# A change to a kernel

A Trainium2 kernel in Tile for eight cores. Each change is traced through the code before it is run; then its result is given, and at the end why.

## The inputs

From the reference program:

~~~python
D_MODEL = 1024
BATCH = 1
SEQ = 512
DEPTH = 2
N_MIXERS = 2
N_RWKV_LAYERS = (DEPTH + 1) // 2
N_ATTN_LAYERS = DEPTH // 2
RWKV_HEAD_SIZE = 64
RWKV_HEADS = D_MODEL // RWKV_HEAD_SIZE
RWKV_DECAY_LORA = max(32, int(round(1.8 * D_MODEL ** 0.5 / 32)) * 32)
RWKV_AAA_LORA = max(32, int(round(1.8 * D_MODEL ** 0.5 / 32)) * 32)
RWKV_MV_LORA = max(32, int(round(1.3 * D_MODEL ** 0.5 / 32)) * 32)
RWKV_GATE_LORA = max(32, int(round(0.6 * D_MODEL ** 0.8 / 32)) * 32)
RWKV_LN_EPS = 64e-5
ATTN_HEAD_DIM = 64
ATTN_HEADS = D_MODEL // ATTN_HEAD_DIM
DILATION_PAIRS = ((128, 1), (512, 4), (2048, 16))
N_GROUPS = len(DILATION_PAIRS)
BAND_BLOCK = max(w // d for w, d in DILATION_PAIRS)
NUM_BUCKETS = 32
MAX_DISTANCE = max(w for w, _ in DILATION_PAIRS)
NEG_INF = -1e30
D_FF = -(-8 * D_MODEL // (3 * 256)) * 256
RMS_EPS = 1e-6
kernel_name = "hybrid_rwkv7_dilated_attn_trunk"
~~~

The reference program's inputs, by name, type and shape, before any split over the cores:

~~~text
x: bfloat16 [1, 512, 1024]
mix_norm: bfloat16 [2, 1024]
ffn_norm: bfloat16 [2, 1024]
ffn_w_in: bfloat16 [2, 1024, 5632]
ffn_w_out: bfloat16 [2, 2816, 1024]
rwkv_mu: bfloat16 [1, 6, 1024]
rwkv_w_rkv: bfloat16 [1, 3, 1024, 1024]
rwkv_w0: bfloat16 [1, 1024]
rwkv_w1: bfloat16 [1, 1024, 64]
rwkv_w2: bfloat16 [1, 64, 1024]
rwkv_a0: bfloat16 [1, 1024]
rwkv_a1: bfloat16 [1, 1024, 64]
rwkv_a2: bfloat16 [1, 64, 1024]
rwkv_v0: bfloat16 [0, 1024]
rwkv_v1: bfloat16 [0, 1024, 32]
rwkv_v2: bfloat16 [0, 32, 1024]
rwkv_g1: bfloat16 [1, 1024, 160]
rwkv_g2: bfloat16 [1, 160, 1024]
rwkv_k_k: bfloat16 [1, 1024]
rwkv_k_a: bfloat16 [1, 1024]
rwkv_r_k: bfloat16 [1, 1024]
rwkv_ln_w: bfloat16 [1, 1024]
rwkv_ln_b: bfloat16 [1, 1024]
rwkv_w_o: bfloat16 [1, 1024, 1024]
attn_w_qkv: bfloat16 [1, 1024, 9216]
attn_q_gain: bfloat16 [1, 3, 64]
attn_k_gain: bfloat16 [1, 3, 64]
attn_w_o: bfloat16 [1, 1024, 1024]
rel_bias: bfloat16 [32, 48]
~~~

## The kernel

This version passes the check below. Parts that the changes do not touch are left out, as marked.

~~~python
import math
import ml_dtypes
import numpy as np
import concourse.bass as bass
from concourse import mybir
from concourse.kernels.custom_comms import mesh
A8 = ("core_a", "core_b", "hbm")
RG = [list(range(8))]
BF = mybir.dt.bfloat16
F32 = mybir.dt.float32
HF = mybir.dt.float16
AF = mybir.ActivationFunctionType
OP = mybir.AluOpType
AX = mybir.AxisListType
NEG = -1e30
T = 512
AGP, AGR, A2A = "R p f -> S p R f", "R p f -> S (R p) f", "R p S f -> S p R f"
DUMP = None
def input_shard_spec():
    return {
        "ffn_w_out": (None, A8, None),
        "rwkv_w_rkv": (None, None, None, A8),
# ... lines 23 to 25 left out
        "rwkv_a2": (None, None, A8),
        "rwkv_g2": (None, None, A8),
        "rwkv_k_k": (None, A8),
        "rwkv_k_a": (None, A8),
        "rwkv_r_k": (None, A8),
        "rwkv_ln_w": (None, A8),
        "rwkv_ln_b": (None, A8),
        "rwkv_w_o": (None, None, A8),
        "attn_w_o": (None, None, A8),
    }
def _bucket(dist):
    dist = np.asarray(dist)
    f = np.log(np.maximum(dist, 1).astype(np.float32) / np.float32(16)) / np.float32(math.log(128.0)) * np.float32(16)
    large = np.minimum(16 + f.astype(np.int32), 31)
    return np.where(dist < 16, dist, large)
# ... lines 41 to 71 left out
def kernel(tc, ins, outs):
    nc = tc.nc
    V, S, G, PE = nc.vector, nc.scalar, nc.gpsimd, nc.tensor
    out = outs[0]
    pid = nc.sync.partition_id()
    vpid = V.partition_id()
    cm_np, oh_np, fm_np = _constants()
# ... lines 79 to 82 left out
    with (
        tc.sbuf_pool(name="sb", bufs=1) as sb,
        tc.psum_pool(name="pp", bufs=8) as pp,
        tc.tile_pool(name="dr", bufs=1, space=bass.MemoryType.DRAM) as dr,
        tc.manual_schedule(engines={mybir.EngineType.Activation, mybir.EngineType.PE, mybir.EngineType.DVE, mybir.EngineType.Pool}),
    ):
        cur = [sb]
        def tl(name, shape, dt=BF, tag=None, bufs=None, pool=None):
            return (pool or cur[0]).tile(shape, dt, name=name, tag=tag or name, bufs=bufs)
        phase = tc.sbuf_pool(name="pa", bufs=1)
        pa = phase.__enter__()
        def ps(name, shape=(128, 512), dt=F32):
            return pp.tile(list(shape), dt, name=name, tag="ps")
        def ld(t, src, eng=None):
            (eng or nc.sync).dma_start(out=t, in_=src)
        def dump(name, ap):
            if DUMP == name:
                n, w = ap.shape[0], ap.shape[1]
                d = tl("dump", [n, w])
                V.tensor_copy(out=d[:], in_=ap)
                nc.sync.dma_start(out=out[0, 0:n, 0:w], in_=d[:])
        def dump2(name, a, b):
            if DUMP == name:
                d = tl("dump", [128, 512])
                V.tensor_copy(out=d[:, 0:256], in_=a)
                V.tensor_copy(out=d[:, 256:512], in_=b)
                nc.sync.dma_start(out=out[0, 0:128, 0:512], in_=d[:])
        HS = [slice(0, 256), slice(256, 512)]
        def table(name):
            S.preload_act_table_set(name)
        LNEXP, TANH, SILU = "natural_log_exp_and_others", "exp_and_others", "silu_and_others"
# ... lines 114 to 116 left out
        idh = tl("idh", [128, 128], HF)
        x = ins["x"][0]
        xt = []
        for i in range(4):
            if i == 2:
                mu = tl("mu", [128, 6, 8], pool=pa)
                ld(mu[:], ins["rwkv_mu"][0].rearrange("a (p k) -> p a k", k=8))
                g0 = tl("g0", [128, 8])
                ld(g0[:], ins["mix_norm"][0].rearrange("(p k) -> p k", k=8))
            t = tl(f"xt{i}", [128, 1024], pool=pa)
            ld(t[:], x[128 * i:128 * i + 128, :])
            xt.append(t)
            if i == 0:
                ld(idh[:], id_d[:, :])
        cm = tl("cm", [128, 6 * 128 + 256])
        ident, rev, bones, center, o64, r1024 = [cm[:, 128 * i:128 * i + 128] for i in range(6)]
        su, iu, sl, i64 = [cm[:, 768 + 64 * i:832 + 64 * i] for i in range(4)]
        w1, a1, g1 = [tl(n, [128, 8, w], pool=pa) for n, w in (("w1", 64), ("a1", 64), ("g1", 160))]
        wr = tl("wr", [128, 3, 8, 128], pool=pa)
        def load_wr(i):
            ld(wr[:, i], ins["rwkv_w_rkv"][0, i].rearrange("(p k) n -> p k n", k=8))
        load_wr(1)
        for t, n in ((w1, "rwkv_w1"), (a1, "rwkv_a1"), (g1, "rwkv_g1")):
            ld(t[:], ins[n][0].rearrange("(p k) n -> p k n", k=8))
        load_wr(0)
        load_wr(2)
        def load_in(l):
            w = tl(f"wi{l}", [128, 2, 8, 352], pool=sb if l == 0 else None)
            for j in range(2):
                ld(w[:, j], ins["ffn_w_in"][l, :, bass.ds(pid * 352 + 2816 * j, 352)].rearrange("(k p) n -> p k n", p=128))
            return w
        def load_out(l):
            wo = tl(f"wfo{l}", [128, 3, 1024], pool=sb if l == 0 else None)
            for m in range(3):
                n = min(128, 352 - 128 * m)
                ld(wo[0:n, m], ins["ffn_w_out"][l, 128 * m:128 * m + n, :])
            return wo
        names = ("rwkv_w0", "rwkv_a0", "rwkv_k_k", "rwkv_k_a", "rwkv_r_k", "rwkv_ln_w", "rwkv_ln_b")
        vb = tl("vb", [128, 7])
        vf = tl("vecf", [128, 7], F32)
        vec = {n[5:]: vf[:, i:i + 1] for i, n in enumerate(names)}
        for i, n in enumerate(names):
            ld(vb[:, i:i + 1], ins[n][0].rearrange("(p o) -> p o", o=1))
        w2 = tl("w2", [64, 128], pool=pa)
        ld(w2[:], ins["rwkv_w2"][0])
        a2 = tl("a2", [64, 128], pool=pa)
        ld(a2[:], ins["rwkv_a2"][0])
        ld(cm[:], cm_d[:, :])
        gainf = tl("gainf", [128, 3, 8], F32)
        todo = []
        def chore(n):
            for _ in range(n):
                if todo:
                    w, gi, k = todo.pop(0)
                    V.tensor_scalar(out=w[:, :, k], in0=w[:, :, k], scalar1=gainf[:, gi, k:k + 1], scalar2=None, op0=OP.mult)
        def fold(w, gi, eng, ks=range(8)):
            for k in ks:
                eng.tensor_scalar(out=w[:, :, k], in0=w[:, :, k], scalar1=gainf[:, gi, k:k + 1], scalar2=None, op0=OP.mult)
        def const(name, val, dt=F32, shape=(128, 1)):
            t = tl(name, list(shape), dt)
            G.memset(t[:], val)
            return t
        eps6 = const("eps6", 1e-6)
        epsln = const("epsln", 64e-5)
        epskk = const("epskk", 9 * math.log(2.0))
        eps12 = const("eps12", 1e-12)
        one1 = const("one1", 1.0, BF)
        epsr = const("epsr", 1e-6 / 1024, BF, (8, 128))
        rm2 = const("rm2", 1.0, BF, (128, 512))
        G.memset(rm2[:].rearrange("p (c t) -> p c t", t=64)[:, :, 0:1], 0.0)
        cur[0] = pa
        def warm(n):
            scratch = ps("scratch")
            for _ in range(n):
                PE.matmul(scratch[:], rmask[:, 0:128], rmask[:], start=True, stop=True)
        def fill(n):
            scratch = ps("scratch", (128, 256))
            for _ in range(n):
                PE.matmul(scratch[:], rmask[:, 0:128], rmask[:, 0:256], start=True, stop=True)
        gm = tl("gm", [128, 6, 8], F32)
        G.tensor_tensor(out=gm[:], in0=mu[:], in1=g0[:].unsqueeze(1).to_broadcast([128, 6, 8]), op=OP.mult)
        gn = tl("gn", [128, 6, 8], F32)
        G.tensor_tensor(out=gn[:], in0=g0[:].unsqueeze(1).to_broadcast([128, 6, 8]), in1=gm[:], op=OP.subtract)
        g0b = tl("g0b", [128, 8, 64], HF)
        G.tensor_copy(out=g0b[:], in_=g0[:].unsqueeze(2).to_broadcast([128, 8, 64]))
        mub = [tl(f"mub{i}", [128, 8, 64], HF) for i in range(3)]
        for i in range(3):
            G.tensor_tensor(out=mub[i][:], in0=g0b[:], in1=mu[:, 3 + i].unsqueeze(2).to_broadcast([128, 8, 64]), op=OP.mult)
        warm(7)
        ssq = tl("ssq", [128, 4, 2], F32)
        ssqb = [tl(f"ssqb{i}", [128, 1], F32) for i in range(4)]
        rs0 = tl("rs0", [128, 4], F32)
        hT = tl("hT", [128, 8, 513], HF)
        G.memset(hT[:, :, 0:1], 0.0)
        junk = [tl(f"junk{i}", [128, 1024], BF) for i in range(2)]
        def sumsq(i):
            S.activation(out=junk[0][:, 0:512], in_=xt[i][:, 0:512], func=AF.Square, scale=1.0 / 32, accum_out=ssq[:, i, 0:1])
            V.scalar_tensor_tensor(out=junk[1][:, 0:512], in0=xt[i][:, 512:1024], scalar=1.0 / 1024, in1=xt[i][:, 512:1024], op0=OP.mult, op1=OP.mult, accum_out=ssqb[i][:])
            V.tensor_scalar(out=ssqb[i][:], in0=ssqb[i][:], scalar1=1e-6, scalar2=None, op0=OP.add)
        def scales(i):
            S.activation(out=rs0[:, i:i + 1], in_=ssq[:, i, 0:1], func=AF.Ln, bias=ssqb[i][:])
            S.activation(out=rs0[:, i:i + 1], in_=rs0[:, i:i + 1], func=AF.Exp, scale=-0.5)
        dgs, trps = [None] * 4, {}
        def diag(i):
            dgs[i] = tl(f"dg{i}", [128, 128], HF)
            V.tensor_scalar(out=dgs[i][:], in0=idh[:], scalar1=rs0[:, i:i + 1], scalar2=None, op0=OP.mult)
        def flip(i):
            for j in range(2):
                p = trps[i, j] = ps("trp", (128, 4, 128))
                for k in range(4):
                    PE.matmul(p[:, k], xt[i][:, 4 * j + k::8], dgs[i][:], start=True, stop=True)
        def land(i, j):
            o = hT[:, 4 * j:4 * j + 4, 1 + 128 * i:129 + 128 * i]
            if j == 0:
                S.activation(out=o, in_=trps[i, j][:], func=AF.Copy)
            else:
                V.tensor_copy(out=o, in_=trps[i, j][:])
        sumsq(0)
        scales(0)
        sumsq(1)
        diag(0)
        flip(0)
        scales(1)
        sumsq(2)
        diag(1)
        flip(1)
        land(0, 0)
        scales(2)
        land(0, 1)
        diag(2)
        flip(2)
        sumsq(3)
        land(1, 0)
        scales(3)
        land(1, 1)
        diag(3)
        flip(3)
        for i in (2, 3):
            land(i, 0)
            land(i, 1)
        wrs = [tl("wrm", [128, 3, 8, 128], HF), tl("wrn", [128, 3, 8, 128], HF)]
        def scale_k(i, eng, j, k):
            t, gg = wrs[1 - j], (gn, gm)[j]
            eng.tensor_scalar(out=t[:, i, k], in0=wr[:, i, k], scalar1=gg[:, i, k:k + 1], scalar2=None, op0=OP.mult)
        def scale_w(i, eng, which=(0, 1)):
            for j in which:
                t, gg = wrs[1 - j], (gn, gm)[j]
                for k in range(8):
                    if eng is S:
                        S.activation(out=t[:, i, k], in_=wr[:, i, k], func=AF.Copy, scale=gg[:, i, k:k + 1])
                    else:
                        eng.tensor_scalar(out=t[:, i, k], in0=wr[:, i, k], scalar1=gg[:, i, k:k + 1], scalar2=None, op0=OP.mult)
        scale_w(1, S, (0,))
        scale_w(1, G, (1,))
        table(TANH)
        ho = tl("ho", [128, 8, 65], HF)
        V.tensor_copy(out=ho[:], in_=hT[:, :, bass.ds(vpid * 64, 65)])
        xx = tl("xx", [128, 8, 64], HF)
        V.tensor_tensor(out=xx[:], in0=ho[:, :, 0:64], in1=ho[:, :, 1:65], op=OP.subtract)
        hog = tl("hog", [128, 8, 64], HF)
        V.tensor_tensor(out=hog[:], in0=ho[:, :, 1:65], in1=g0b[:], op=OP.mult)
        xm = []
        for i in range(3):
            t = tl(f"xm{i}", [128, 8, 64], HF)
            V.tensor_tensor(out=t[:], in0=xx[:], in1=mub[i][:], op=OP.mult)
            V.tensor_tensor(out=t[:], in0=t[:], in1=hog[:], op=OP.add)
            xm.append(t)
        def mix_part(p, i, ks, hooks={}):
            for k in ks:
                PE.matmul(p[:], wrs[k < 8][:, i, k % 8], hT[:, k % 8, (k < 8):512 + (k < 8)], start=(k == 0), stop=(k == 15))
                if k + 1 in hooks:
                    hooks[k + 1]()
        pl = [ps("pl", (128, 2, 64)) for _ in range(2)]
        def lora(parts):
            for o, n, t, w, c in ((0, 64, xm[0], w1, 0), (1, 64, xm[1], a1, 0), (2, 128, xm[2], g1, 0), (3, 32, xm[2], g1, 128))[parts]:
                for k in range(8):
                    PE.matmul(pl[o // 2][0:n, o % 2], w[:, k, c:c + n], t[:, k], start=(k == 0), stop=(k == 7))
        pk_ = ps("prkv")
        mix_part(pk_, 1, range(16), {8: lambda: lora(slice(0, 2))})
        V.tensor_copy(out=vf[:], in_=vb[:])
        hv = tl("hv", [128, 4], F32)
        V.tensor_scalar(out=hv[:, 0:1], in0=vec["w0"], scalar1=0.5, scalar2=None, op0=OP.mult)
        V.tensor_scalar(out=hv[:, 1:2], in0=vec["a0"], scalar1=0.5, scalar2=None, op0=OP.mult)
        V.tensor_scalar(out=hv[:, 2:3], in0=vec["k_a"], scalar1=0.5, scalar2=None, op0=OP.mult)
        V.tensor_scalar(out=hv[:, 3:4], in0=vec["k_a"], scalar1=-0.5, scalar2=1.0, op0=OP.mult, op1=OP.add)
        for k in range(8):
            scale_k(0, V, 0, k)
        hwa_s = tl("hwa_s", [64, 2, 64], HF)
        S.activation(out=hwa_s[:, 0], in_=pl[0][0:64, 0], func=AF.Tanh)
        S.activation(out=hwa_s[:, 1], in_=pl[0][0:64, 1], func=AF.Copy)
        sg = tl("sg", [128, 2, 64], F32)
        G.memset(sg[:], 0.0)
        hg_s = tl("hg_s", [128, 2, 64], HF)
        for k in range(6):
            scale_k(0, V, 1, k)
        hwa = tl("hwa", [64, 8, 2, 64], HF)
        hgx = tl("hgx", [128, 8, 2, 64], HF)
        hw, ha, hga, hgb = hwa[:, :, 0], hwa[:, :, 1], hgx[:, :, 0], hgx[0:32, :, 1]
        pat = "R p a f -> S p R a f"
        bh = tc.collective(replica_groups=RG, shared_outs=[hwa[:], hgx[:]], sems=2)
        cc = bh.__enter__()
        cc.wait_inc(cc.sems[0], cc.remote_dma_broadcast_einops(hwa[:], hwa_s[:], remote_sem=cc.sems[0], repeat=pat), acquire=[hwa[:]])
        ex = tl("ex", [128, 8, 66], BF)
        G.memset(ex[:, :, 0:2], 1.0)
        def copy_s(name, p):
            t = tl(name, [128, 512], HF)
            S.activation(out=t[:], in_=p[:], func=AF.Copy)
            return t
        k_ = copy_s("kf", pk_)
        kks = tl("kks", [128, 512], HF)
        V.tensor_scalar(out=kks[:], in0=k_[:], scalar1=vec["k_k"], scalar2=None, op0=OP.mult)
        sq = tl("sq", [128, 512], BF)
        V.tensor_tensor(out=sq[:], in0=kks[:], in1=kks[:], op=OP.mult)
        hk = {}
        def rates():
            pw = ps("pw")
            PE.matmul(pw[:].rearrange("p (r t) -> p r t", t=64), w2[:], hw, start=True, stop=True)
            pa_ = ps("pa")
            PE.matmul(pa_[:].rearrange("p (r t) -> p r t", t=64), a2[:], ha, start=True, stop=True)
            lora(slice(2, 4))
            tw = tl("tw", [128, 512], F32, tag="xt0")
            S.activation(out=tw[:], in_=pw[:], func=AF.Tanh, scale=0.5, bias=hv[:, 0:1])
            ta = tl("ta", [128, 512], HF)
            S.activation(out=sg[:, 0], in_=pl[1][:, 0], func=AF.Tanh, scale=0.5)
            S.activation(out=sg[0:32, 1], in_=pl[1][0:32, 1], func=AF.Tanh, scale=0.5)
            S.activation(out=ta[:], in_=pa_[:], func=AF.Tanh, scale=0.5, bias=hv[:, 1:2])
            hk["tw"], hk["ta"] = tw, ta
        def lengths():
            pk = ps("pk")
            PE.matmul(pk[:], bones, sq[:], start=True, stop=True)
            hk["pk"] = pk
        rates()
        tw, ta = hk["tw"], hk["ta"]
        table(LNEXP)
        c0 = 0.5 * math.exp(-0.5)
        ldc = tl("ldc", [128, 512], F32, tag="xt1")
        V.tensor_scalar(out=ldc[:], in0=tw[:], scalar1=-c0, scalar2=-c0, op0=OP.mult, op1=OP.add)
        V.tensor_scalar(out=hg_s[:], in0=sg[:], scalar1=0.5, scalar2=0.5, op0=OP.mult, op1=OP.add)
        cc.wait_inc(cc.sems[1], cc.remote_dma_broadcast_einops(hgx[:], hg_s[:], remote_sem=cc.sems[1], repeat=pat), acquire=[hgx[:]])
        bh.__exit__(None, None, None)
        scale_w(2, G)
        token = tl("token", [1, 8], HF)
        first = nc.sync.dma_start(out=token[:], in_=hgx[0:1, 0, 0, 0:8])
        cur[0] = sb
        with tc.issue_after(first.ins if hasattr(first, "ins") else first):
            gains = tl("gains", [128, 3, 8], pool=sb)
            for i, gsrc in enumerate((ins["ffn_norm"][0], ins["mix_norm"][1], ins["ffn_norm"][1])):
                ld(gains[:, i], gsrc.rearrange("(k p) -> p k", p=128))
            wi0 = load_in(0)
            g2a = tl("g2a", [128, 128], pool=pa)
            ld(g2a[:], ins["rwkv_g2"][0, 0:128])
            g2b = tl("g2b", [32, 128], pool=pa)
            ld(g2b[:], ins["rwkv_g2"][0, 128:160])
            xs = tl("xs", [128, 4, 128], pool=pa)
            ld(xs[:], x[:, bass.ds(pid * 128, 128)].rearrange("(i p) d -> p i d", p=128))
            wo0 = tl("wo0", [128, 8, 128], pool=sb)
            ld(wo0[:], ins["rwkv_w_o"][0].rearrange("(k p) n -> p k n", p=128))
            wq = tl("wq", [128, 9, 8, 128])
            for j in range(9):
                ld(wq[:, j], ins["attn_w_qkv"][0, :, bass.ds(pid * 128 + 1024 * j, 128)].rearrange("(k p) n -> p k n", p=128))
        cur[0] = pa
        for k in range(6, 8):
            scale_k(0, V, 1, k)
        pr_ = ps("prkv")
        mix_part(pr_, 0, range(16), {2: lengths})
        cum = tl("cum", [128, 512], F32, tag="xt2")
        V.tensor_tensor_scan(out=cum[:], data0=rm2[:], data1=ldc[:], initial=0.0, op0=OP.mult, op1=OP.add)
        rn = tl("rn", [128, 512], F32)
        V.tensor_scalar(out=rn[:], in0=hk["pk"][:], scalar1=1e-24, scalar2=None, op0=OP.max)
        rnb = tl("rnb", [128, 512], F32)
        S.activation(out=rnb[:], in_=rn[:], func=AF.Ln, scale=float(2 ** 18))
        S.activation(out=rnb[:], in_=rnb[:], func=AF.Exp, scale=-0.5, bias=epskk[:])
        def c3(t):
            return t[:].rearrange("p (c t) -> p c t", t=64)
        S.activation(out=ex[:, :, 2:66], in_=c3(cum), func=AF.Exp)
        e0, e1 = ex[:, :, 1:65], ex[:, :, 2:66]
        e2 = tl("e2", [128, 512], BF)
        S.activation(out=e2[:], in_=cum[:], func=AF.Exp, scale=-1.0)
        lamc = tl("lamc", [128, 8], F32)
        S.activation(out=lamc[:], in_=c3(cum)[:, :, 63], func=AF.Exp)
        r_ = copy_s("rf", pr_)
        pv0 = ps("prkv")
        vat = [0]
        def vstep(n):
            for k in range(vat[0], min(16, vat[0] + n)):
                PE.matmul(pv0[:], wrs[k < 8][:, 2, k % 8], hT[:, k % 8, (k < 8):512 + (k < 8)], start=(k == 0), stop=(k == 15))
            vat[0] += n
        vstep(2)
        kkn = tl("kkn", [128, 512], HF)
        V.tensor_tensor(out=kkn[:], in0=kks[:], in1=rnb[:], op=OP.mult)
        at = tl("at", [128, 512], BF)
        V.tensor_tensor(out=c3(at), in0=c3(kkn), in1=e0, op=OP.mult)
        av = tl("av", [128, 512], HF)
        V.tensor_scalar(out=av[:], in0=ta[:], scalar1=-0.5, scalar2=-0.5, op0=OP.mult, op1=OP.add)
        bv = tl("bv", [128, 512], HF)
        V.tensor_tensor(out=bv[:], in0=kkn[:], in1=av[:], op=OP.mult)
        bt = tl("bt", [128, 512], BF)
        V.tensor_tensor(out=bt[:], in0=bv[:], in1=e2[:], op=OP.mult)
        rk = tl("rk", [128, 512], HF)
        kco = tl("kco", [128, 512], HF)
        k2 = tl("k2", [128, 512], HF)
        kt = tl("kt", [128, 512], BF)
        rt = tl("rt", [128, 512], BF)
        def make_kt():
            V.tensor_scalar(out=kco[:], in0=ta[:], scalar1=hv[:, 2:3], scalar2=hv[:, 3:4], op0=OP.mult, op1=OP.add)
            V.tensor_tensor(out=k2[:], in0=k_[:], in1=kco[:], op=OP.mult)
            V.tensor_tensor(out=kt[:], in0=k2[:], in1=e2[:], op=OP.mult)
            G.tensor_scalar(out=rk[:], in0=k2[:], scalar1=vec["r_k"], scalar2=None, op0=OP.mult)
            G.tensor_tensor(out=rk[:], in0=rk[:], in1=r_[:], op=OP.mult)
            fold(wi0, 0, G, (2,))
        def make_rt():
            V.tensor_tensor(out=c3(rt), in0=c3(r_), in1=e1, op=OP.mult)
        G.tensor_copy(out=gainf[:], in_=gains[:])
        fold(wi0, 0, G, range(2))
        def hc(hf):
            for c in range(4 * hf, 4 * hf + 4):
                for h in range(2):
                    yield slice(64 * h, 64 * h + 64), slice(64 * c, 64 * c + 64), slice(64 * c - 256 * hf, 64 * c + 64 - 256 * hf)
        def quad(p, lhs, rhs, hf, ll=False, rl=False):
            for a, b, l in hc(hf):
                PE.matmul(p[a, l], lhs[a, l if ll else b], rhs[a, l if rl else b], start=True, stop=True)
        def v3(ap):
            return ap.rearrange("p (c t) -> p c t", t=64)
        def bc(mask, n=8):
            return mask.unsqueeze(1).to_broadcast([128, n, 64])
        def masked(name, hf, pairs, mask, dt=HF):
            p = ps("p" + name)
            for j, (lhs, rhs) in enumerate(pairs):
                quad(p[:, 256 * j:256 * j + 256], lhs, rhs, hf)
            n = 256 * len(pairs)
            t = tl(f"{name}{hf}", [128, n], BF)
            V.tensor_tensor(out=v3(t[:]), in0=v3(p[:, 0:n]), in1=bc(mask, n // 64), op=OP.mult)
            return t
        def tok(name, src, dt=BF):
            p = ps("p" + name)
            for hf in range(2):
                for a, b, l in hc(hf):
                    PE.matmul(p[a, b], src[a, b], ident[a, a], start=True, stop=True)
            t = tl(name, [128, 512], dt)
            S.activation(out=t[:], in_=p[:], func=AF.Copy)
            return t
        H2 = range(2)
        toks = {}
        toks["att"] = tok("att", at)
        vstep(3)
        toks["btt"] = tok("btt", bt)
        cp, cq, tT, akT = [0, 0], [0, 0], [0, 0], [0, 0]
        for hf in H2:
            cp[hf] = masked("pN", hf, ((at, bt),), sl)[:]
            cq[hf] = masked("qT", hf, ((bt, at),), su)[:]
        vstep(4)
        for hf in H2:
            t = tl(f"tT{hf}", [128, 256], HF)
            V.tensor_tensor(out=v3(t[:]), in0=v3(cq[hf]), in1=bc(i64, 4), op=OP.add)
            tT[hf] = t[:]
        rbk = [None, None]
        held = {}
        def power(lev, hf):
            n = 512 if lev < 4 else 256
            pp2 = ps("pp2")
            quad(pp2[:, 0:256], cq[hf], cp[hf], hf, True, True)
            if lev < 4:
                quad(pp2[:, 256:512], cp[hf], cq[hf], hf, True, True)
            t = tl(f"npq{hf}", [128, 512], HF, bufs=2)
            S.activation(out=t[:, 0:n], in_=pp2[:, 0:n], func=AF.Copy)
            cp[hf], cq[hf] = t[:, 0:256], t[:, 256:512]
        def absorb(hf):
            pt = ps("pt", (128, 256))
            quad(pt[:], cp[hf], tT[hf], hf, True, True)
            nt = tl(f"nt{hf}", [128, 256], HF, bufs=2)
            V.tensor_tensor(out=nt[:], in0=pt[:], in1=tT[hf], op=OP.add)
            tT[hf] = nt[:]
        for lev in range(5):
            for hf in H2:
                if lev > 0:
                    absorb(hf)
                power(lev, hf)
            if lev == 0:
                vstep(2)
                make_kt()
            if lev == 1:
                vstep(2)
                make_rt()
            if lev == 2:
                vstep(3)
                v_ = copy_s("vf", pv0)
                for f in H2:
                    akT[f] = masked("akT", f, ((kt, at),), su)[:]
            if lev == 3:
                toks["vt"] = tok("vt", v_, HF)
                rbk[0] = masked("rbk", 0, ((bt, rt), (kt, rt)), iu)
        zs = tl("zs", [128, 512], HF)
        pz = ps("pz")
        for hf in H2:
            quad(pz[:, HS[hf]], akT[hf], toks["vt"], hf, True, False)
        S.activation(out=zs[:], in_=pz[:], func=AF.Copy)
        absorb(0)
        att, vt, btt = [toks[n] for n in ("att", "vt", "btt")]
        ktt = tl("ktt", [128, 512])
        W, U0, MT, GT, pNn, py = [[None, None] for _ in range(6)]
        def part_w(hf, hook=None):
            pW = ps("pW", (128, 256))
            quad(pW[:], tT[hf], att, hf, True, False)
            W[hf] = tl(f"W{hf}", [128, 256], BF)
            S.activation(out=W[hf][:], in_=pW[:], func=AF.Copy)
            pU = ps("pU", (128, 256))
            quad(pU[:], tT[hf], zs, hf, True, False)
            if hook:
                hook()
            U0[hf] = tl(f"U0{hf}", [128, 256], HF)
            V.tensor_copy(out=U0[hf][:], in_=pU[:])
        def make_ktt():
            p = ps("pktt")
            for hf in H2:
                for a, b, l in hc(hf):
                    PE.matmul(p[a, b], kt[a, b], ident[a, a], start=True, stop=True)
            S.activation(out=ktt[:], in_=p[:], func=AF.Copy)
        def part_m(hf, hook=None):
            pM = ps("pM", (128, 256))
            quad(pM[:], W[hf], btt, hf, True, False)
            if hook:
                hook()
            MT[hf] = tl(f"MT{hf}", [128, 256], BF)
            V.tensor_tensor(out=v3(MT[hf][:]), in0=v3(pM[:]), in1=bc(i64, 4), op=OP.add)
            pNn[hf] = ps("pNn", (128, 256))
            for i, (a, b, l) in enumerate(hc(hf)):
                PE.matmul(pNn[hf][a, l], btt[a, b], U0[hf][a, l], start=(i < 2), stop=False, skip_group_check=True)
                PE.matmul(pNn[hf][a, l], ktt[a, b], vt[a, b], start=False, stop=True, skip_group_check=True)
        def part_g(hf, hook=None):
            pG = ps("pG", (128, 256))
            quad(pG[:], W[hf], rbk[hf], hf, True, True)
            if hook:
                hook()
            GT[hf] = tl(f"GT{hf}", [128, 256], HF)
            V.tensor_tensor(out=GT[hf][:], in0=pG[:], in1=rt[:, HS[hf]], op=OP.add)
            py[hf] = ps("py", (128, 256))
            for i, (a, b, l) in enumerate(hc(hf)):
                l2 = slice(l.start + 256, l.stop + 256)
                PE.matmul(py[hf][a, l], U0[hf][a, l], rbk[hf][a, l], start=(i < 2), stop=False, skip_group_check=True)
                PE.matmul(py[hf][a, l], vt[a, b], rbk[hf][a, l2], start=False, stop=True, skip_group_check=True)
        def bank(c):
            return c // 4, slice(64 * (c % 4), 64 * (c % 4) + 64)
        st = {}
        def advance(c):
            f, l = bank(c)
            if c > 0:
                for h in range(2):
                    a = slice(64 * h, 64 * h + 64)
                    PE.matmul(pNn[f][a, l], MT[f][a, l], st[c][a], start=False, stop=True, skip_group_check=True)
            s = tl(f"st{c}", [128, 64], HF)
            V.tensor_scalar(out=s[:], in0=pNn[f][:, l], scalar1=lamc[:, c:c + 1], scalar2=None, op0=OP.mult)
            st[c + 1] = s
        def readout(c):
            f, l = bank(c)
            for h in range(2):
                a = slice(64 * h, 64 * h + 64)
                PE.matmul(py[f][a, l], st[c][a], GT[f][a, l], start=False, stop=True, skip_group_check=True)
        gnt = {}
        def norm_a(hf):
            yb = tl("yb", [128, 256], HF, bufs=2)
            if hf == 0:
                S.activation(out=yb[:], in_=py[hf][:], func=AF.Copy)
            else:
                V.tensor_copy(out=yb[:], in_=py[hf][:])
            gnt[hf] = yb
        def norm_b(hf):
            pc = ps("pc", (128, 256))
            PE.matmul(pc[:], center, gnt[hf][:], start=True, stop=True)
            ysq = tl("ysq", [128, 256], BF, bufs=2)
            S.activation(out=ysq[:], in_=pc[:], func=AF.Square)
            gnt[hf] = (pc, ysq)
        def bonus():
            G.tensor_tensor(out=bg[:], in0=pbs[:], in1=v_[:], op=OP.mult)
            G.tensor_tensor(out=bg[:], in0=bg[:], in1=gate[:], op=OP.mult)
            G.tensor_tensor(out=bg[:], in0=bg[:], in1=gb[:], op=OP.add)
        def norm_c(hf):
            pc, ysq = gnt[hf]
            pv = ps("pv", (128, 256))
            PE.matmul(pv[:], o64, ysq[:], start=True, stop=True)
            yc = tl("yc", [128, 256], F32, bufs=2)
            V.tensor_tensor(out=yc[:], in0=pc[:], in1=gw[:, HS[hf]], op=OP.mult)
            rl = tl("rl", [128, 256], F32, bufs=2)
            S.activation(out=rl[:], in_=pv[:], func=AF.Ln, bias=epsln[:])
            S.activation(out=rl[:], in_=rl[:], func=AF.Exp, scale=-0.5)
            gnt[hf] = (yc, rl)
        def norm_d(hf):
            pc, rl = gnt[hf]
            yn = tl("yn", [128, 256], F32, bufs=2)
            V.tensor_tensor(out=yn[:], in0=pc[:], in1=rl[:], op=OP.mult)
            yo = tl(f"yo{hf}", [128, 256], HF)
            V.tensor_tensor(out=yo[:], in0=yn[:], in1=bg[:, HS[hf]], op=OP.add)
            return yo
        def block(outs, n):
            return tc.collective(replica_groups=RG, shared_outs=outs, sems=n)
        def send(cc, i, *pairs):
            inc = 0
            for dst, src, pat in pairs:
                kw = {"rearrange": pat} if pat == A2A else {"repeat": pat}
                inc += cc.remote_dma_broadcast_einops(dst, src, remote_sem=cc.sems[i], **kw)
            return cc, i, inc, [d for d, _, _ in pairs]
        def recv(sent):
            cc, i, inc, outs = sent
            cc.wait_inc(cc.sems[i], inc, acquire=outs)
        def big(name):
            return tl(name, [128, 8, 256], HF, pool=sb)
        last = {}
        def mix_out(name, hf, ga, w, res):
            p = ps("pgp", (128, 256))
            for k in range(8):
                PE.matmul(p[:], w[:, k], ga[:, k], start=(k == 0), stop=(k == 7))
            t = tl(f"xr{name}{hf}", [128, 256], HF, pool=sb)
            V.tensor_tensor(out=t[:], in0=p[:], in1=res, op=OP.add)
            return t
        def square(xr):
            s2 = tl("s2", [128, 256], BF, bufs=2, pool=sb)
            S.activation(out=s2[:], in_=xr[:], func=AF.Square)
            return s2
        def sumrow(s2):
            p = ps("pss", (1, 256))
            PE.matmul(p[:], one1[:], s2[:], start=True, stop=True)
            row = tl("row", [1, 256], BF, bufs=2, pool=sb)
            V.tensor_copy(out=row[:], in_=p[:])
            return row
        def rstd(hf, sp):
            pr = ps("prs", (128, 256))
            PE.matmul(pr[:], r1024[0:8], sp[:], start=True, stop=True)
            rs = tl(f"rs{hf}", [128, 256], F32)
            S.activation(out=rs[:], in_=pr[:], func=AF.Ln, bias=eps6[:])
            S.activation(out=rs[:], in_=rs[:], func=AF.Exp, scale=-0.5)
            return rs
        def gu_mm(m, hg, w, hook=None):
            n = min(128, 352 - 128 * m)
            p = ps("pf", (128, 2, 256))
            for j in range(2):
                for k in range(8):
                    PE.matmul(p[0:n, j], w[:, j, k, 128 * m:128 * m + n], hg[:, k], start=(k == 0), stop=(k == 7))
                if j == 0 and hook:
                    hook()
            return p
        def gu_ev(m, p, rs):
            n = min(128, 352 - 128 * m)
            gu = tl("gu", [128, 2, 256], HF, bufs=3)
            V.tensor_tensor(out=gu[0:n], in0=p[0:n], in1=rs[0:n].unsqueeze(1).to_broadcast([n, 2, 256]), op=OP.mult)
            return gu
        def act(hf, m, gu):
            n = min(128, 352 - 128 * m)
            s_ = tl("silu", [128, 256], HF, bufs=3)
            S.activation(out=s_[0:n], in_=gu[0:n, 0], func=AF.Silu)
            a = tl(f"act{hf}{m}", [128, 256], HF)
            last["act"] = V.tensor_tensor(out=a[0:n], in0=s_[0:n], in1=gu[0:n, 1], op=OP.mult)
            return a, n
        def gate_up(hf, m, hg, rs, w):
            return act(hf, m, gu_ev(m, gu_mm(m, hg, w), rs))
        def evac(i, o, p):
            if i % 2 == 0:
                S.activation(out=o, in_=p, func=AF.Copy)
            else:
                V.tensor_copy(out=o, in_=p)
        def ffn_out(hf, acts, wo, hook=None):
            snd = big(f"ga{hf}")
            for e in range(4):
                p = ps("pfo", (128, 2, 256))
                for d in range(2):
                    c = 128 * (2 * e + d)
                    for m, (a, n) in enumerate(acts):
                        PE.matmul(p[:, d], wo[0:n, m, c:c + 128], a[0:n], start=(m == 0), stop=(m == 2))
                evac(e, snd[:, 2 * e:2 * e + 2], p[:])
                if e == 1 and hook:
                    hook()
            return snd
        def ffn_sum(name, hf, rcv, res):
            p = ps("pfs", (128, 256))
            for k in range(8):
                PE.matmul(p[:], ident, rcv[:, k], start=(k == 0), stop=(k == 7))
            t = tl(f"xf{name}{hf}", [128, 256], HF)
            V.tensor_tensor(out=t[:], in0=p[:], in1=res[:], op=OP.add)
            return t
        yo, ga = [0, 0], [big(f"ga{hf}") for hf in H2]
        hg, sp = [big(f"hg{hf}") for hf in H2], [tl(f"sp{hf}", [8, 256], pool=sb) for hf in H2]
        bw = block([t[:] for t in ga + hg + sp], 6)
        cc = bw.__enter__()
# ... lines 698 to 701 left out
        pg = ps("pg")
        PE.matmul(pg[:].rearrange("p (r t) -> p r t", t=64), g2a[:], hga, start=True, stop=False)
        PE.matmul(pg[:].rearrange("p (r t) -> p r t", t=64), g2b[:], hgb, start=False, stop=True)
        part_w(0, lambda: absorb(1))
        make_ktt()
# ... lines 707 to 716 left out
        bonus()
        fold(wi0, 0, G, range(3, 7))
        advance(1)
        part_m(1, lambda: advance(2))
        prb = ps("prbk")
        rbk[1] = tl("rbk1", [128, 512], BF)
        def rbk1(j, lhs):
            c = slice(256 * j, 256 * j + 256)
            quad(prb[:, c], lhs, rt, 1)
            V.tensor_tensor(out=v3(rbk[1][:, c]), in0=v3(prb[:, c]), in1=bc(iu, 4), op=OP.mult)
# ... lines 727 to 748 left out
        yo[1] = norm_d(1)
        fold(wi0, 0, V, (7,))
        px = ps("px", (128, 512))
        for i in range(4):
            PE.matmul(px[:, 128 * i:128 * i + 128], xs[:, i], ident, start=True, stop=True)
        x0 = tl("x0", [128, 512], HF, pool=sb)
        S.activation(out=x0[:], in_=px[:], func=AF.Copy)
        g1_ = send(cc, 1, (ga[1][:], yo[1][:], AGP))
# ... lines 757 to 760 left out
        def rowsum(cc, i, hf, sp):
            late[hf] = send(cc, i, (sp[hf][:], sumrow(s2[hf])[:], AGR))
        x1[0] = mix_out("a", 0, ga[0], wo0, x0[:, HS[0]])
        h0_ = send(cc, 2, (hg[0][:], x1[0][:], AGP))
        s2[0] = square(x1[0])
        fill(6)
        rowsum(cc, 3, 0, sp)
        recv(g1_)
        x1[1] = mix_out("a", 1, ga[1], wo0, x0[:, HS[1]])
        h1_ = send(cc, 4, (hg[1][:], x1[1][:], AGP))
        s2[1] = square(x1[1])
        fill(2)
        recv(h0_)
        g00 = gu_mm(0, hg[0], wi0, lambda: rowsum(cc, 5, 1, sp))
        recv(late[0])
        recv(h1_)
# ... lines 777 to 779 left out
        phase = tc.sbuf_pool(name="pb", bufs=1)
        cur[0] = phase.__enter__()
        token1 = tl("token1", [1, 8])
        go = nc.sync.dma_start(out=token1[:], in_=sp[1][0:1, 0:8])
        with tc.issue_after(go.ins if hasattr(go, "ins") else go):
            ffw0 = wi0, load_out(0)
            oh = tl("oh", [33, 3, 512])
            ld(oh[:], oh_d[:, :, :])
            fm = tl("fm", [128, 516], F32)
            ld(fm[:], fm_d[:, :])
            tb = tl("tb", [33, 3, 2])
            G.memset(tb[32:33], 1.0)
            ld(tb[0:32], ins["rel_bias"].rearrange("b (g x) -> b g x", g=3)[:, :, bass.ds(pid * 2, 2)])
            qkg = tl("qkg", [128, 6])
            for h in range(2):
                ld(qkg[64 * h:64 * h + 64, 0:3], ins["attn_q_gain"][0].rearrange("g e -> e g"))
                ld(qkg[64 * h:64 * h + 64, 3:6], ins["attn_k_gain"][0].rearrange("g e -> e g"))
            qkgf = tl("qkgf", [128, 6], F32)
        G.tensor_scalar(out=qkgf[:, 0:3], in0=qkg[:, 0:3], scalar1=0.125, scalar2=None, op0=OP.mult)
        G.tensor_copy(out=qkgf[:, 3:6], in_=qkg[:, 3:6])
        todo += [(wq, 1, k) for k in range(8)]
        def second(rs, sp):
            rs[1] = rstd(1, sp[1])
            table(SILU)
# ... lines 804 to 818 left out
        tvd = dr.tile([2, 3, 512], BF, name="tvd")
        tvs = tl("tvs", [66, 512], pool=sb)
        p = ps("tvp", (66, 512))
        for g in range(3):
            PE.matmul(p[32 * g:32 * g + 2], tb[:, g], oh[:, g], start=True, stop=True)
        for g in range(3):
            S.activation(out=tvs[32 * g:32 * g + 2], in_=p[32 * g:32 * g + 2], func=AF.Copy)
            ld(tvd[:, g], tvs[32 * g:32 * g + 2])
        biasr = tl("biasr", [128, 2, 512], pool=sb)
        bias = tl("bias", [128, 2, 512], pool=sb)
        for h in range(2):
            for g, (o, n) in enumerate(((0, 256), (256, 128), (384, 128))):
                v = tvd[h:h + 1, g, :]
                ld(biasr[:, h, o:o + n], bass.AP(v.tensor, v.offset, [[1, 128], [1, n]]))
        acts[1].append(gate_up(1, 1, hg[1], rs[1], ffw0[0]))
        chore(2)
# ... lines 835 to 844 left out
        def finish_a():
            x2[1] = ffn_sum("a", 1, rcv[1], x1[1])
            late["h"] = send(cc, 4, (hg2[1][:], x2[1][:], AGP))
            s2[1] = square(x2[1])
        wo1 = tl("wo1", [128, 8, 128])
        def finish_b():
            rowsum(cc, 5, 1, sp2)
            recv(late["h"])
            recv(late[1])
            bf.__exit__(None, None, None)
            token2 = tl("token2", [1, 8])
            go = nc.sync.dma_start(out=token2[:], in_=sp2[1][0:1, 0:8])
            with tc.issue_after(go.ins if hasattr(go, "ins") else go):
                late["ffw1"] = load_in(1), load_out(1)
                ld(wo1[:], ins["attn_w_o"][0].rearrange("(k p) n -> p k n", p=128))
        qk = [[tl(f"qk{g}{c}", [128, 512], HF) for c in range(2)] for g in range(3)]
        vv = [tl(f"vg{g}", [128, 4, 128], HF) for g in range(3)]
# ... lines 862 to 866 left out
        def qk_a(hf, g):
            p = ps("pqk", (128, 2, 256))
            for c in range(2):
                for k in range(8):
                    PE.matmul(p[:, c], wq[:, 3 * g + c, k], hg2[hf][:, k], start=(k == 0), stop=(k == 7))
            s1 = tl("s1", [128, 2, 256], BF, bufs=2)
            S.activation(out=s1[:], in_=p[:], func=AF.Square)
            held[hf, g] = (p, s1)
        def qk_b(hf, g):
            p, s1 = held[hf, g]
            p2 = ps("pqs", (128, 2, 256))
            for c in range(2):
                PE.matmul(p2[:, c], o64, s1[:, c], start=True, stop=False)
                PE.matmul(p2[:, c], epsr[:], sp2[hf][:], start=False, stop=True)
            l1 = tl("l1", [128, 2, 256], F32, bufs=2)
            S.activation(out=l1[:], in_=p2[:], func=AF.Ln, bias=eps12[:])
            S.activation(out=l1[:], in_=l1[:], func=AF.Exp, scale=-0.5)
            for c in range(2):
                V.scalar_tensor_tensor(out=qk[g][c][:, HS[hf]], in0=p[:, c], scalar=qkgf[:, 3 * c + g:3 * c + g + 1], in1=l1[:, c], op0=OP.mult, op1=OP.mult)
        def rcols(hf):
            prc = ps("prc", (128, 2))
            for b in range(2):
                PE.matmul(prc[:, b:b + 1], sp2[hf][:, 128 * b:128 * b + 128], r1024[0:8, 0:1], start=True, stop=True)
            o = rcol[:, 0, 2 * hf:2 * hf + 2]
            S.activation(out=o, in_=prc[:], func=AF.Ln, bias=eps6[:])
            S.activation(out=o, in_=o, func=AF.Exp, scale=-0.5)
        def class_rcols():
            prc = ps("prc", (128, 4))
            for hf in H2:
                for r in range(4):
                    PE.matmul(prc[64 * hf:64 * hf + 64, r:r + 1], sp2[hf][:, r::4], r1024[0:8, 0:1], start=True, stop=True)
            o = rcol[:, 1]
            S.activation(out=o, in_=prc[:], func=AF.Ln, bias=eps6[:])
            S.activation(out=o, in_=o, func=AF.Exp, scale=-0.5)
        def proj_v0(hf):
            p = ps("pvv", (128, 2, 128))
            for b in range(2):
                for k in range(8):
                    PE.matmul(p[:, b], hg2[hf][:, k, 128 * b:128 * b + 128], wq[:, 2, k], start=(k == 0), stop=(k == 7))
            V.tensor_tensor(out=vv[0][:, 2 * hf:2 * hf + 2], in0=p[:], in1=rcol[:, 0, 2 * hf:2 * hf + 2].unsqueeze(2).to_broadcast([128, 2, 128]), op=OP.mult)
        def proj_vc(g, part):
            if part == 0:
                held["v"] = ps("pvv", (128, 4, 128))
            p = held["v", g] = held["v"]
            for r in (2 * part, 2 * part + 1):
                for k in range(8):
                    for hf in H2:
                        PE.matmul(p[64 * hf:64 * hf + 64, r], hg2[hf][:, k, r::4], wq[:, 3 * g + 2, k], start=(k == 0), stop=(k == 7))
        def scale_vc(g):
            p = held["v", g]
            V.tensor_tensor(out=vv[g][:], in0=p[:], in1=rcol[:, 1].unsqueeze(2).to_broadcast([128, 4, 128]), op=OP.mult)
        def flip_bias():
            for h in range(2):
                p = ps("pbi")
                PE.matmul(p[:], rev, biasr[:, h], start=True, stop=True)
                V.tensor_copy(out=bias[:, h], in_=p[:])
        def logits(s, h, e):
            a = slice(64 * h, 64 * h + 64)
            p = ps("plg")
            x_ = tl("plgb", [128, 512], F32, bufs=3)
            lo = 128 if (s == 0 and e == 0) else 0
            for j in range(2):
                b = 2 * e + j
                o = 256 * j
                z = lo if j == 0 else 0
                if s == 0:
                    PE.matmul(p[:, o + z:o + 256], qk[0][0][a, 128 * b:128 * b + 128], qk[0][1][a, 128 * b - 128 + z:128 * b + 128], start=True, stop=True)
                else:
                    for g in range(2):
                        PE.matmul(p[:, o + 128 * g:o + 128 * g + 128], qk[1 + g][0][a, b::4], qk[1 + g][1][a, b::4], start=True, stop=True)
            for j in range(2):
                z = lo if j == 0 else 0
                o = 256 * j
                V.tensor_tensor_reduce(
                    out=x_[:, o + z:o + 256], in0=p[:, o + z:o + 256], in1=bias[:, h, 256 * s + z:256 * s + 256],
                    scale=-1.0, scalar=-NEG, op0=OP.add, op1=OP.min, accum_out=stat[:, 2 * s, 0, h, 2 * e + j:2 * e + j + 1],
                )
            return x_, lo
        def expo(s, h, e, p, lo):
            x_ = tl("pexp", [128, 512], HF, bufs=3)
            for j in range(2):
                z = 256 * j + (lo if j == 0 else 0)
                S.activation(out=x_[:, z:256 * j + 256], in_=p[:, z:256 * j + 256], func=AF.Exp, scale=-1.0, bias=stat[:, 2 * s, 0, h, 2 * e + j:2 * e + j + 1], accum_out=stat[:, 2 * s, 1, h, 2 * e + j:2 * e + j + 1])
            return x_, lo
        def turn(s, h, e, x_, lo):
            pt_ = ps("ptr", (128, 512), HF)
            for j in range(lo // 128, 4):
                PE.transpose(pt_[:, 128 * j:128 * j + 128], x_[:, 128 * j:128 * j + 128], idh[:])
            return pt_, lo
        def keep(i, s, h, e, pt_, lo):
            V.tensor_copy(out=pT[:, s, h, e, lo:512], in_=pt_[:, lo:512])
        U = [(0, 0, 0), (0, 1, 0), (0, 0, 1), (0, 1, 1), (1, 0, 0), (1, 1, 0), (1, 0, 1), (1, 1, 1)]
        L = {}
        def lg(*ii):
            for i in ii:
                L[i] = logits(*U[i])
        def ex(*ii):
            for i in ii:
                L[i] = expo(*U[i], *L[i])
        def tr(*ii):
            for i in ii:
                L[i] = turn(*U[i], *L[i])
        def kp(*ii):
            for i in ii:
                keep(i, *U[i], *L[i])
# ... lines 972 to 983 left out
        def pv_near():
            for h in range(2):
                hh = slice(64 * h, 64 * h + 64)
                for b in range(4):
                    o = po[b // 2][hh, 0, 128 * (b % 2):128 * (b % 2) + 128]
                    q = pT[:, 0, h, b // 2, 256 * (b % 2):256 * (b % 2) + 256]
                    if b > 0:
                        PE.matmul(o, vv[0][:, b - 1, hh], q[:, 0:128], start=True, stop=False)
                    PE.matmul(o, vv[0][:, b, hh], q[:, 128:256], start=(b == 0), stop=True)
        def pv_far(e):
            for h in range(2):
                hh = slice(64 * h, 64 * h + 64)
                for r in (2 * e, 2 * e + 1):
                    q = pT[:, 1, h, e, 256 * (r % 2):256 * (r % 2) + 256]
                    for hf in H2:
                        o = po[hf][hh, 1, r::4]
                        PE.matmul(o, vv[1][:, r, hh], q[:, 64 * hf:64 * hf + 64], start=True, stop=False)
                        PE.matmul(o, vv[2][:, r, hh], q[:, 128 + 64 * hf:192 + 64 * hf], start=False, stop=True)
# ... lines 1002 to 1064 left out
        V.tensor_copy(out=stat[:, 1].rearrange("p a b c -> p (a b) c"), in_=prm[0][:])
        pv_far(0)
        pv_far(1)
        M = tl("M", [128, 2, 4], F32)
        V.tensor_tensor(out=M[:], in0=stat[:, 0, 0], in1=stat[:, 1, 0], op=OP.min)
        ww = tl("ww", [128, 2, 2, 4], F32)
        V.tensor_tensor(out=ww[:].rearrange("p a b c -> p a (b c)"), in0=M[:].rearrange("p b c -> p (b c)").unsqueeze(1).to_broadcast([128, 2, 8]), in1=stat[:, 0:2, 0].rearrange("p a b c -> p a (b c)"), op=OP.subtract)
# ... lines 1072 to 1076 left out
        V.tensor_tensor(out=zz[:], in0=ww[:], in1=stat[:, 0:2, 1], op=OP.mult)
        zt = tl("zt", [128, 2, 4], F32)
        V.tensor_tensor(out=zt[:], in0=zz[:, 0], in1=zz[:, 1], op=OP.add)
        V.reciprocal(out=zt[:], in_=zt[:])
        wv = tl("wv", [128, 2, 2, 4], HF)
        V.tensor_tensor(out=wv[:].rearrange("p a b c -> p a (b c)"), in0=ww[:].rearrange("p a b c -> p a (b c)"), in1=zt[:].rearrange("p b c -> p (b c)").unsqueeze(1).to_broadcast([128, 2, 8]), op=OP.mult)
        x3, rs3, acts = [[0, 0] for _ in range(3)]
        ga = [big(f"ga{hf}") for hf in H2]
        hgt = tl("hgt", [128, 2, 8, 256], HF)
        hg3, sp3 = [hgt[:, 0], hgt[:, 1]], [tl(f"sp{hf}", [8, 256], pool=sb) for hf in H2]
        ba = block([t[:] for t in ga] + hg3 + [t[:] for t in sp3], 6)
        cc = ba.__enter__()
        gs = []
        oT = [0, 0]
        for hf in H2:
# ... lines 1092 to 1098 left out
            oT[hf] = tl(f"oT{hf}", [128, 256], HF)
            V.tensor_tensor(out=oT[hf][:], in0=oo[:, 0], in1=oo[:, 1], op=OP.add)
            gs.append(send(cc, hf, (ga[hf][:], oT[hf][:], AGP)))
        dump2("oT", oT[0][:], oT[1][:])
# ... lines 1103 to 1118 left out
        xsel = tl("xsel", [128, 4, 128], HF)
        ld(xsel[:].unsqueeze(1), hgt[:, bass.ds(pid // 4, 1), bass.ds((pid % 2) * 4, 4), bass.ds(((pid // 2) % 2) * 128, 128)])
        rs3[0] = rstd(0, sp3[0])
        g00 = gu_ev(0, g00, rs3[0])
# ... lines 1123 to 1125 left out
        CH = tuple((128 * j, 128) for j in range(4))
        fina, finb = [tl(f"fin{j}", [128, 8, 256], BF) for j in range(2)]
        fin = [t[:, :, o:o + 128] for t in (fina, finb) for o in (0, 128)]
        rcv = [tl(f"rc{j}", [128, 8, n], HF) for j, (_, n) in enumerate(CH)]
        be = block([t[:] for t in rcv] + fin, 8)
        cc = be.__enter__()
        wo = ffw1[1]
        snds = [tl(f"snd{j}", [128, 8, w], HF) for j, (_, w) in enumerate(CH)]
        def piece(j, ii=range(4)):
            c, w = CH[j]
            snd = snds[j]
            for i in ii:
                p = ps("pfo", (128, 2, w))
                for m in range(3):
                    a, n = acts[i // 2][m]
                    PE.matmul(p[:], a[0:n, 128 * (i % 2):128 * (i % 2) + 128], wo[0:n, m].rearrange("p (f c) -> p f c", f=2)[:, :, c:c + w], start=(m == 0), stop=(m == 2))
                evac(i, snd[:, 2 * i:2 * i + 2], p[:])
            if ii[-1] == 3:
                return send(cc, j, (rcv[j][:], snd[:], A2A))
        def total(j):
            recv(es[j])
            c, w = CH[j]
            p = ps("pfs", (128, w))
            for k in range(w // 128):
                PE.matmul(p[:, 128 * k:128 * k + 128], xsel[:, c // 128 + k], ident, start=(k == 0), stop=False, skip_group_check=True)
            for k in range(8):
                PE.matmul(p[:], ident, rcv[j][:, k], start=False, stop=(k == 7), skip_group_check=True)
            xo = tl(f"xo{j}", [128, w], BF)
            V.tensor_copy(out=xo[:], in_=p[:])
            return send(cc, 4 + j, (fin[j], xo[:], AGP))
# ... lines 1156 to 1164 left out
        oo_ = out[0].rearrange("(i p) (f j n) -> j f p i n", p=128, f=2, j=2)
        for j, t in enumerate((fina, finb)):
            for b in range(2):
                ld(oo_[j, b], t[:, b::2], (nc.sync, nc.scalar)[b])
        phase.__exit__(None, None, None)
~~~

## The check

Each version is built for the chip and then run in the instruction-level simulator with its race detector on. The run must end, and the outputs must be finite and agree with the reference within bounds. A version can fail by a data race, a semaphore race, a deadlock, NaN or inf, wrong values, a read of memory that it has not written, or a refusal by the build. The simulator fills memory that was never written with NaN and refuses most reads of bytes that still belong to an earlier tile. Tile gives a tile its slot at its first write; tiles of one tag take their slots in the order in which the code first writes them, while other ready work may be reordered; a deadlock over slots is found when the kernel is built.

## Change 1, to the kernel above

~~~diff
--- before.py
+++ after.py
@@ -318,6 +318,27 @@
         cc.wait_inc(cc.sems[0], cc.remote_dma_broadcast_einops(hwa[:], hwa_s[:], remote_sem=cc.sems[0], repeat=pat), acquire=[hwa[:]])
         ex = tl("ex", [128, 8, 66], BF)
         G.memset(ex[:, :, 0:2], 1.0)
+        scale_w(2, G)
+        token = tl("token", [1, 8], HF)
+        first = nc.sync.dma_start(out=token[:], in_=hwa[0:1, 0, 0, 0:8])
+        cur[0] = sb
+        with tc.issue_after(first.ins if hasattr(first, "ins") else first):
+            gains = tl("gains", [128, 3, 8], pool=sb)
+            for i, gsrc in enumerate((ins["ffn_norm"][0], ins["mix_norm"][1], ins["ffn_norm"][1])):
+                ld(gains[:, i], gsrc.rearrange("(k p) -> p k", p=128))
+            wi0 = load_in(0)
+            g2a = tl("g2a", [128, 128], pool=pa)
+            ld(g2a[:], ins["rwkv_g2"][0, 0:128])
+            g2b = tl("g2b", [32, 128], pool=pa)
+            ld(g2b[:], ins["rwkv_g2"][0, 128:160])
+            xs = tl("xs", [128, 4, 128], pool=pa)
+            ld(xs[:], x[:, bass.ds(pid * 128, 128)].rearrange("(i p) d -> p i d", p=128))
+            wo0 = tl("wo0", [128, 8, 128], pool=sb)
+            ld(wo0[:], ins["rwkv_w_o"][0].rearrange("(k p) n -> p k n", p=128))
+            wq = tl("wq", [128, 9, 8, 128])
+            for j in range(9):
+                ld(wq[:, j], ins["attn_w_qkv"][0, :, bass.ds(pid * 128 + 1024 * j, 128)].rearrange("(k p) n -> p k n", p=128))
+        cur[0] = pa
         def copy_s(name, p):
             t = tl(name, [128, 512], HF)
             S.activation(out=t[:], in_=p[:], func=AF.Copy)
@@ -354,35 +375,14 @@
         V.tensor_scalar(out=hg_s[:], in0=sg[:], scalar1=0.5, scalar2=0.5, op0=OP.mult, op1=OP.add)
         cc.wait_inc(cc.sems[1], cc.remote_dma_broadcast_einops(hgx[:], hg_s[:], remote_sem=cc.sems[1], repeat=pat), acquire=[hgx[:]])
         bh.__exit__(None, None, None)
-        scale_w(2, G)
-        token = tl("token", [1, 8], HF)
-        first = nc.sync.dma_start(out=token[:], in_=hgx[0:1, 0, 0, 0:8])
-        cur[0] = sb
-        with tc.issue_after(first.ins if hasattr(first, "ins") else first):
-            gains = tl("gains", [128, 3, 8], pool=sb)
-            for i, gsrc in enumerate((ins["ffn_norm"][0], ins["mix_norm"][1], ins["ffn_norm"][1])):
-                ld(gains[:, i], gsrc.rearrange("(k p) -> p k", p=128))
-            wi0 = load_in(0)
-            g2a = tl("g2a", [128, 128], pool=pa)
-            ld(g2a[:], ins["rwkv_g2"][0, 0:128])
-            g2b = tl("g2b", [32, 128], pool=pa)
-            ld(g2b[:], ins["rwkv_g2"][0, 128:160])
-            xs = tl("xs", [128, 4, 128], pool=pa)
-            ld(xs[:], x[:, bass.ds(pid * 128, 128)].rearrange("(i p) d -> p i d", p=128))
-            wo0 = tl("wo0", [128, 8, 128], pool=sb)
-            ld(wo0[:], ins["rwkv_w_o"][0].rearrange("(k p) n -> p k n", p=128))
-            wq = tl("wq", [128, 9, 8, 128])
-            for j in range(9):
-                ld(wq[:, j], ins["attn_w_qkv"][0, :, bass.ds(pid * 128 + 1024 * j, 128)].rearrange("(k p) n -> p k n", p=128))
-        cur[0] = pa
-        for k in range(6, 8):
-            scale_k(0, V, 1, k)
         pr_ = ps("prkv")
         mix_part(pr_, 0, range(16), {2: lengths})
         cum = tl("cum", [128, 512], F32, tag="xt2")
-        V.tensor_tensor_scan(out=cum[:], data0=rm2[:], data1=ldc[:], initial=0.0, op0=OP.mult, op1=OP.add)
+        for k in range(6, 8):
+            scale_k(0, V, 1, k)
         rn = tl("rn", [128, 512], F32)
         V.tensor_scalar(out=rn[:], in0=hk["pk"][:], scalar1=1e-24, scalar2=None, op0=OP.max)
+        V.tensor_tensor_scan(out=cum[:], data0=rm2[:], data1=ldc[:], initial=0.0, op0=OP.mult, op1=OP.add)
         rnb = tl("rnb", [128, 512], F32)
         S.activation(out=rnb[:], in_=rn[:], func=AF.Ln, scale=float(2 ** 18))
         S.activation(out=rnb[:], in_=rnb[:], func=AF.Exp, scale=-0.5, bias=epskk[:])
~~~

### Trace

1. The diff, hunk by hunk.
 - Hunk 1 inserts, after `G.memset(ex[:, :, 0:2], 1.0)`, the block `scale_w(2, G)`, the `token` DMA (source now `hwa[0:1, 0, 0, 0:8]`, formerly `hgx`), and the loads of `gains`, `wi0`, `g2a`, `g2b`, `xs`, `wo0` and `wq`, with `cur[0]` set to sb and back to pa.
 - Hunk 2 removes that block after `bh.__exit__` and removes `for k in range(6, 8): scale_k(0, V, 1, k)` from before `pr_`. It puts those two calls after `mix_part(pr_, 0, ...)` and moves the scan into `cum` below `rn`.

2. The moved block: does anything in it need `hgx`? The token source is `hwa`, acquired by `cc.wait_inc(cc.sems[0], ..., acquire=[hwa[:]])` a few lines above. The token tile is [1, 8] HF and `hwa[0:1, 0, 0, 0:8]` is eight HF values, so shape and dtype agree. The second wait on `cc.sems[1]` stays in place and still precedes `bh.__exit__`. `hgx` is next read by the `pg` matmuls, through `hga` and `hgb`, far below its acquire. No wait left with the block.

3. Names and pools of the block. `cur[0]` was pa before it and is pa after it, so `kf`, `kks` and the rest remain in pa. `wq` still goes to sb. `gains` is read later by `G.tensor_copy(out=gainf[:], in_=gains[:])`, and `wi0` by `fold`; both follow their loads. The tiles are the same in number and size, so no space sum changes.

4. `scale_w(2, G)` earlier on Pool: it reads `wr[:, 2]`, from `load_wr(2)`, and `gn`, `gm`, which Pool produced earlier. It writes `wrs[1][:, 2]` and `wrs[0][:, 2]`, read only by `vstep`. The writers precede the readers in the code.

5. The moved `scale_k` calls. `scale_k(0, V, 1, k)` has j = 1, so `t = wrs[1 - j]` is `wrs[0]`, the tile `wrm`, and each call writes `wrm[:, 0, k]`. Writers of `wrm[:, 0]` up to `pr_`: `for k in range(6): scale_k(0, V, 1, k)`, giving k = 0 to 5. `scale_w(1, G, (1,))` fills index 1 and `scale_w(2, G)` index 2. Nothing else printed writes slices 6 and 7 of index 0.

6. Readers: `mix_part(pr_, 0, range(16), {2: lengths})` uses `wrs[k < 8][:, i, k % 8]`.
 - k = 0: `wrs[1][:, 0, 0]`, written by `scale_k(0, V, 0, 0)`.
 - k = 7: `wrs[1][:, 0, 7]`, written by the loop over eight.
 - k = 8: `wrs[0][:, 0, 0]`, written.
 - k = 13: `wrs[0][:, 0, 5]`, written.
 - k = 14: `wrs[0][:, 0, 6]`, whose write now comes later in the code.
 - k = 15: `wrs[0][:, 0, 7]`, likewise.

7. Could Tile still order the write before the matmul? Dependencies follow the order in which instructions are traced: at k = 14 and 15 no write of those bytes exists yet, so there is nothing to wait for. The later `scale_k` becomes a write after a read, and DVE waits for PE. Is that a deadlock? PE's matmuls need nothing from the moved DVE instructions, and `lengths` needs only `sq`, made earlier. No cycle results. Nor is it an unordered pair, since the write-after-read edge orders it.

8. What do the bytes hold? `wrm` is an untagged tile in pa with bufs=1, first written in part by `scale_w(1, G, (1,))`, so it owns its slot; the two slices of 128 HF columns (256 bytes each per partition) have had no write. The matmuls at k = 14 and 15 take them as the stationary operand. The simulator fills such bytes with NaN; if the read itself were let through, `pr_`, then `r_`, `rt` and the output would be NaN.

9. The scan move: `cum` is now written after `rn`, which reads `hk["pk"]` set by the hook at k + 1 = 2. `ldc` and `rm2` are older. The readers of `cum`, the `Exp` activations into `ex`, `e2` and `lamc`, still follow it. The tag `xt2` gets its one later tile as before. Nothing is found here.

10. Weighing: the block move holds, closed by the `acquire=[hwa[:]]` line. The certain fault, on every schedule, is the read at k = 14 of `wrm[:, 0, 6]` before any write. It should be met as a read of never-written memory, with NaN as its consequence; E is the near alternative.

Verdict before the run: it reads memory that it has not written, or goes out of bounds (chance of passing: 3 in 100).

### Result

The version read memory that it had not written, or went out of bounds.

~~~text
concourse.bass_interp.WorkerFailure: Worker process crashed during simulation: 1 (exit code 1), 2 (exit code 1), 3 (exit code 1), 4 (exit code 1), 5 (exit code 1), 6 (exit code 1), 7 (exit code 1), 8 (exit code 1)
Worker 1 raised RuntimeError: Attempt to read data for sbuf tensor wrm_275 (id: 50) accessed memory that's uninitialized
(The other workers' errors are in this exception's `raised`, and on stderr.)
~~~

## Trying a fix

Steps 6 and 8 found this: worker 1's "wrm_275" is `wrm`, uninitialized in slices `[:, 0, 6]` and `[:, 0, 7]` at k = 14 and 15. The two `scale_k` calls must precede their readers in `mix_part`, the matmuls at k = 14 and 15; the scan can stay late. No other printed reader has this slip.

~~~diff
--- before.py
+++ after.py
@@ -376,9 +376,9 @@
         cc.wait_inc(cc.sems[1], cc.remote_dma_broadcast_einops(hgx[:], hg_s[:], remote_sem=cc.sems[1], repeat=pat), acquire=[hgx[:]])
         bh.__exit__(None, None, None)
+        for k in range(6, 8):
+            scale_k(0, V, 1, k)
         pr_ = ps("prkv")
         mix_part(pr_, 0, range(16), {2: lengths})
         cum = tl("cum", [128, 512], F32, tag="xt2")
-        for k in range(6, 8):
-            scale_k(0, V, 1, k)
         rn = tl("rn", [128, 512], F32)
         V.tensor_scalar(out=rn[:], in0=hk["pk"][:], scalar1=1e-24, scalar2=None, op0=OP.max)
~~~

Slices 6 and 7 of `wrm[:, 0]` are written before k = 14 and 15 read them, so PE waits for DVE. Those calls need only `wr` and `gm`, and no cycle forms. The load block stays early behind `hwa`, and the scan stays after `rn`, before its readers. Tile sizes and counts do not change. The remaining risk is an ordering fault in the early block that the crash hid. Chance of passing: 92 in 100.

The patched version passed the check.

The run confirms that with the two calls ahead of `mix_part` no uninitialized read is left and nothing else fails; the patched version was not run on a chip. The patch cures the fault: the reads at k = 14 and 15 now wait for their writes. It gives up the change's later place for those calls. A hook in `mix_part` at 8 could mend it too. The block move and the scan move passed together, neither tested alone.

## Why change 1 failed

Tile orders a read only after writes traced before it. Before the change, the two `scale_k` calls stood directly above `pr_ = ps("prkv")`, so the last two matmuls of `mix_part` had writes to wait for. The message names the tile and not the slice; by the code the first such read is the one at k = 14.

A chip would be harmed too (not run): PE would multiply whatever those bytes held, and `pr_` would take two wrong terms out of sixteen.

The trace in hindsight. The forecast before the run of the change was right. Steps 5 and 6 decided it, by listing which k the early loop writes and mapping the last two trips onto slices; step 7 explained why Tile adds no order that would help. Step 3 is right that "`wq` still goes to sb": `tl` takes `pool or cur[0]`, and `cur[0] = sb` holds there. One clause of step 7 is too narrow: `lengths` needs not only `sq` but also `bones`, a view of `cm`, whose load stands earlier in the code, so its finding of no cycle stands. The result settles the doubt left in step 8: the simulator refused the read itself, and no NaN was reported. The patched version's pass agrees with steps 2, 3, 4 and 9, which found nothing wrong in the moved block and the moved scan. The deciding steps rested on no left-out lines, since none are left out between `wrs = [tl("wrm", ...` and `pr_`; step 2's claim about the next reader of `hgx` does pass over left-out lines just before `pg`.

To carry over. When a loop that fills slices of a tile is moved past a consumer, list which slices each remaining loop writes and evaluate the consumer's index at its last trips, because Tile orders a read only after writes traced before it.
